# Host-side repacking of the input, output and modulation weights into per-load slabs, with the matching DMA loads, SBUF views and landing counts

A Trainium2 kernel in raw Bass, reviewed for correctness before it was run.

## The reference

~~~python
import math
import jax, jax.numpy as jnp
from jax import lax
import numpy as np
D_MODEL = 1024
BATCH = 1
SEQ = 1024
DEPTH = 2
DEC_BATCH = 8
DEC_SEQ = 16
PAST_LEN = 512
CHUNK = 64
QBLOCK = 128
EPS = 1e-6
NEG = -1e30
CONV_W = 256
CONV_K = 3
MLA_HEADS = 4
Q_LORA = 256
KV_LORA = 128
QK_NOPE = 128
QK_ROPE = 64
V_HEAD = 128
MLA_W = MLA_HEADS * V_HEAD
MLA_THETA = 10000.0
MLA_SCALE = (QK_NOPE + QK_ROPE) ** -0.5
SWA_HEADS = 4
SWA_KV_HEADS = 2
SWA_G = SWA_HEADS // SWA_KV_HEADS
SWA_HD = 64
SWA_W = SWA_HEADS * SWA_HD
WINDOW = 128
SWA_CACHE = WINDOW - CHUNK
SWA_THETA = 150000.0
D_MIX = CONV_W + MLA_W + SWA_W
IN_SIZES = (CONV_W, CONV_W, CONV_W, CONV_W,
            Q_LORA, KV_LORA, QK_ROPE, MLA_W,
            SWA_HEADS * SWA_HD, SWA_KV_HEADS * SWA_HD, SWA_KV_HEADS * SWA_HD, SWA_W)
D_IN = sum(IN_SIZES)
kernel_name = "hybrid_stream_conv_mla_swasink_step"
def _split_points():
    pts, acc = [], 0
    for s in IN_SIZES[:-1]:
        acc += s
        pts.append(acc)
    return pts
def rmsnorm(x, g):
    x32 = x.astype(jnp.float32)
    y = x32 * lax.rsqrt(jnp.mean(x32 * x32, axis=-1, keepdims=True) + EPS)
    return (y * g.astype(jnp.float32)).astype(x.dtype)
def rope(x, pos, theta):
    half = x.shape[-1] // 2
    inv = theta ** (-jnp.arange(half, dtype=jnp.float32) / half)
    ang = pos.astype(jnp.float32)[:, None] * inv[None, :]
    shape = (ang.shape[0],) + (1,) * (x.ndim - 3) + (half,)
    cos = jnp.cos(ang).reshape(shape)
    sin = jnp.sin(ang).reshape(shape)
    x1 = x[..., :half].astype(jnp.float32)
    x2 = x[..., half:].astype(jnp.float32)
    return jnp.concatenate([x1 * cos - x2 * sin, x1 * sin + x2 * cos], axis=-1).astype(x.dtype)
def causal_conv3(u, buf, w):
    T = u.shape[1]
    ua = jnp.concatenate([buf.astype(u.dtype), u], axis=1)
    y = w[0] * ua[:, 0:T] + w[1] * ua[:, 1:T + 1] + w[2] * ua[:, 2:T + 2]
    return y, ua[:, -(CONV_K - 1):]
def mla_attention(q_nope, q_rope, k_nope, k_rope, v, mask):
    s = (jnp.einsum('bqhd,bkhd->bhqk', q_nope, k_nope)
         + jnp.einsum('bqhd,bkd->bhqk', q_rope, k_rope)).astype(jnp.float32) * MLA_SCALE
    if mask is not None:
        s = jnp.where(mask[None, None], s, NEG)
    p = jax.nn.softmax(s, axis=-1)
    return jnp.einsum('bhqk,bkhd->bqhd', p.astype(v.dtype), v)
def sink_attention(q, k, v, sink, mask):
    s = jnp.einsum('bnqhgd,bnkhd->bnhgqk', q, k).astype(jnp.float32) * (q.shape[-1] ** -0.5)
    if mask is not None:
        s = jnp.where(mask[None, :, None, None], s, NEG)
    sk = sink.astype(jnp.float32).reshape(SWA_KV_HEADS, SWA_G)[None, None, :, :, None, None]
    m = jnp.maximum(jnp.max(s, axis=-1, keepdims=True), sk)
    p = jnp.exp(s - m)
    p = p / (jnp.sum(p, axis=-1, keepdims=True) + jnp.exp(sk - m))
    return jnp.einsum('bnhgqk,bnkhd->bnqhgd', p.astype(v.dtype), v)
def hybrid_layer(x, c, pos, norm_g, w_mod, b_mod, w_in, conv_w, q_norm_g, kv_norm_g,
                 w_uq, w_ukv, swa_sink, w_out, past):
    B, T, _ = x.shape
    mod = jax.nn.silu(c) @ w_mod + b_mod
    shift, scale, gate = jnp.split(mod, 3, axis=-1)
    h = rmsnorm(x, norm_g) * (1.0 + scale[:, None]) + shift[:, None]
    z = h @ w_in
    (cv_h, cv_b, cv_c, cv_g, m_q, m_kv, m_kr, m_g, s_q, s_k, s_v, s_g) = jnp.split(z, _split_points(), axis=-1)
    buf = jnp.zeros((B, CONV_K - 1, CONV_W), x.dtype) if past is None else past[0]
    cy, conv_state = causal_conv3(cv_c * cv_h, buf, conv_w)
    out_conv = cv_b * cy * jax.nn.silu(cv_g)
    cq = rmsnorm(m_q, q_norm_g)
    qm = (cq @ w_uq).reshape(B, T, MLA_HEADS, QK_NOPE + QK_ROPE)
    q_nope = qm[..., :QK_NOPE]
    q_rope = rope(qm[..., QK_NOPE:], pos, MLA_THETA)
    ckv = rmsnorm(m_kv, kv_norm_g)
    krope = rope(m_kr, pos, MLA_THETA)
    if past is None:
        ckv_all, kr_all = ckv, krope
    else:
        ckv_all = jnp.concatenate([past[1].astype(ckv.dtype), ckv], axis=1)
        kr_all = jnp.concatenate([past[2].astype(krope.dtype), krope], axis=1)
    kv = (ckv_all @ w_ukv).reshape(B, ckv_all.shape[1], MLA_HEADS, QK_NOPE + V_HEAD)
    k_nope, v_mla = kv[..., :QK_NOPE], kv[..., QK_NOPE:]
    if past is None:
        nb = T // QBLOCK
        qn_b = jnp.moveaxis(q_nope.reshape(B, nb, QBLOCK, MLA_HEADS, QK_NOPE), 1, 0)
        qr_b = jnp.moveaxis(q_rope.reshape(B, nb, QBLOCK, MLA_HEADS, QK_ROPE), 1, 0)
        key_chunk = jnp.arange(T) // CHUNK
        def one_block(args):
            qn, qr, i = args
            q_chunk = (i * QBLOCK + jnp.arange(QBLOCK)) // CHUNK
            mask = key_chunk[None, :] <= q_chunk[:, None]
            return mla_attention(qn, qr, k_nope, kr_all, v_mla, mask)
        o = lax.map(one_block, (qn_b, qr_b, jnp.arange(nb)))
        o_mla = jnp.moveaxis(o, 0, 1).reshape(B, T, MLA_W)
    else:
        o_mla = mla_attention(q_nope, q_rope, k_nope, kr_all, v_mla, None).reshape(B, T, MLA_W)
    out_mla = o_mla * jax.nn.silu(m_g)
    q = rope(s_q.reshape(B, T, SWA_HEADS, SWA_HD), pos, SWA_THETA)
    k = rope(s_k.reshape(B, T, SWA_KV_HEADS, SWA_HD), pos, SWA_THETA)
    v = s_v.reshape(B, T, SWA_KV_HEADS, SWA_HD)
    if past is None:
        nc = T // CHUNK
        qb = q.reshape(B, nc, CHUNK, SWA_KV_HEADS, SWA_G, SWA_HD)
        kc = k.reshape(B, nc, CHUNK, SWA_KV_HEADS, SWA_HD)
        vc = v.reshape(B, nc, CHUNK, SWA_KV_HEADS, SWA_HD)
        pad = ((0, 0), (1, 0), (0, 0), (0, 0), (0, 0))
        k_band = jnp.concatenate([jnp.pad(kc, pad)[:, :nc], kc], axis=2)
        v_band = jnp.concatenate([jnp.pad(vc, pad)[:, :nc], vc], axis=2)
        valid = (jnp.arange(nc)[:, None] > 0) | (jnp.arange(2 * CHUNK)[None, :] >= CHUNK)
        o_swa = sink_attention(qb, k_band, v_band, swa_sink, valid[:, None, :]).reshape(B, T, SWA_W)
        swa_k_state, swa_v_state = k[:, T - SWA_CACHE:], v[:, T - SWA_CACHE:]
    else:
        k_all = jnp.concatenate([past[3].astype(k.dtype), k], axis=1)[:, None]
        v_all = jnp.concatenate([past[4].astype(v.dtype), v], axis=1)[:, None]
        qb = q.reshape(B, 1, T, SWA_KV_HEADS, SWA_G, SWA_HD)
        o_swa = sink_attention(qb, k_all, v_all, swa_sink, None).reshape(B, T, SWA_W)
        swa_k_state, swa_v_state = k, v
    out_swa = o_swa * jax.nn.silu(s_g)
    out = jnp.concatenate([out_conv, out_mla, out_swa], axis=-1) @ w_out
    x = x + gate[:, None] * out
    return x, (conv_state, ckv, krope, swa_k_state, swa_v_state)
def setup_inputs(seed: int = 0) -> dict:
    key = jax.random.key(seed)
    ks = jax.random.split(key, 21)
    def nrm(k, shape, scale):
        return jax.random.normal(k, shape, jnp.float32) * scale
    return {
        "x_prompt": nrm(ks[0], (BATCH, SEQ, D_MODEL), 1.0),
        "x_sample": nrm(ks[1], (DEC_BATCH, DEC_SEQ, D_MODEL), 1.0),
        "c_prompt": nrm(ks[2], (BATCH, D_MODEL), 1.0),
        "c_sample": nrm(ks[3], (DEC_BATCH, D_MODEL), 1.0),
        "cache_conv": nrm(ks[4], (DEPTH, DEC_BATCH, CONV_K - 1, CONV_W), 1.0),
        "cache_mla_ckv": nrm(ks[5], (DEPTH, DEC_BATCH, PAST_LEN, KV_LORA), 1.0),
        "cache_mla_krope": nrm(ks[6], (DEPTH, DEC_BATCH, PAST_LEN, QK_ROPE), 1.0),
        "cache_swa_k": nrm(ks[7], (DEPTH, DEC_BATCH, SWA_CACHE, SWA_KV_HEADS, SWA_HD), 1.0),
        "cache_swa_v": nrm(ks[8], (DEPTH, DEC_BATCH, SWA_CACHE, SWA_KV_HEADS, SWA_HD), 1.0),
        "norm_g": 1.0 + nrm(ks[9], (DEPTH, D_MODEL), 0.05),
        "w_mod": nrm(ks[10], (DEPTH, D_MODEL, 3 * D_MODEL), D_MODEL ** -0.5),
        "b_mod": nrm(ks[11], (DEPTH, 3 * D_MODEL), 0.01),
        "w_in": nrm(ks[12], (DEPTH, D_MODEL, D_IN), D_MODEL ** -0.5),
        "conv_w": nrm(ks[13], (DEPTH, CONV_K, CONV_W), CONV_K ** -0.5),
        "q_norm_g": 1.0 + nrm(ks[14], (DEPTH, Q_LORA), 0.05),
        "kv_norm_g": 1.0 + nrm(ks[15], (DEPTH, KV_LORA), 0.05),
        "w_uq": nrm(ks[16], (DEPTH, Q_LORA, MLA_HEADS * (QK_NOPE + QK_ROPE)), Q_LORA ** -0.5),
        "w_ukv": nrm(ks[17], (DEPTH, KV_LORA, MLA_HEADS * (QK_NOPE + V_HEAD)), KV_LORA ** -0.5),
        "swa_sink": nrm(ks[18], (DEPTH, SWA_HEADS), 1.0),
        "w_out": nrm(ks[19], (DEPTH, D_MIX, D_MODEL), D_MIX ** -0.5),
        "final_norm_g": 1.0 + nrm(ks[20], (D_MODEL,), 0.05),
    }
def reference(x_prompt, x_sample, c_prompt, c_sample, cache_conv, cache_mla_ckv, cache_mla_krope,
              cache_swa_k, cache_swa_v, norm_g, w_mod, b_mod, w_in, conv_w, q_norm_g, kv_norm_g,
              w_uq, w_ukv, swa_sink, w_out, final_norm_g):
    past_len = cache_mla_ckv.shape[2]
    pos_p = jnp.arange(x_prompt.shape[1], dtype=jnp.int32)
    pos_s = past_len + jnp.arange(x_sample.shape[1], dtype=jnp.int32)
    xp, xs = x_prompt, x_sample
    st_p, st_s = [], []
    for i in range(DEPTH):
        xp, sp = hybrid_layer(xp, c_prompt, pos_p, norm_g[i], w_mod[i], b_mod[i], w_in[i], conv_w[i],
                              q_norm_g[i], kv_norm_g[i], w_uq[i], w_ukv[i], swa_sink[i], w_out[i], None)
        past = (cache_conv[i], cache_mla_ckv[i], cache_mla_krope[i], cache_swa_k[i], cache_swa_v[i])
        xs, ss = hybrid_layer(xs, c_sample, pos_s, norm_g[i], w_mod[i], b_mod[i], w_in[i], conv_w[i],
                              q_norm_g[i], kv_norm_g[i], w_uq[i], w_ukv[i], swa_sink[i], w_out[i], past)
        st_p.append(sp)
        st_s.append(ss)
    y_prompt = rmsnorm(xp, final_norm_g)
    y_sample = rmsnorm(xs, final_norm_g)
    conv_p = jnp.stack([s[0] for s in st_p])
    conv_s = jnp.stack([s[0] for s in st_s])
    ckv_p = jnp.stack([s[1] for s in st_p])
    ckv_s = jnp.stack([s[1] for s in st_s])
    kr_p = jnp.stack([s[2] for s in st_p])
    kr_s = jnp.stack([s[2] for s in st_s])
    sk_p = jnp.stack([s[3] for s in st_p])
    sk_s = jnp.stack([s[3] for s in st_s])
    sv_p = jnp.stack([s[4] for s in st_p])
    sv_s = jnp.stack([s[4] for s in st_s])
    return (y_prompt, y_sample, conv_p, conv_s, ckv_p, ckv_s, kr_p, kr_s, sk_p, sk_s, sv_p, sv_s)
_drawn_inputs = setup_inputs
def setup_inputs(seed=0):
    import zlib
    import numpy as np
    out = dict(_drawn_inputs(seed))
    spreads = {}
    factors = {'cache_mla_krope': 3.418, 'q_norm_g': 8.0, 'swa_sink': 8.0}
    for name, (base, spread) in spreads.items():
        noise = np.random.default_rng([zlib.crc32(name.encode()), seed]).standard_normal(out[name].shape)
        drawn = base * np.exp(spread * noise) if base else spread * noise
        out[name] = __import__('jax').numpy.asarray(drawn.astype(out[name].dtype))
    for name, factor in factors.items():
        out[name] = (out[name] * factor).astype(out[name].dtype)
    return out
~~~

## The kernel before

This version passed the check below.

Parts that the change does not touch are left out, as marked.

~~~python
import numpy as np
import concourse.bass as bass
from concourse import mybir
F32 = mybir.dt.float32
F32R = mybir.dt.float32r
BF16 = mybir.dt.bfloat16
ACT = mybir.ActivationFunctionType
ALU = mybir.AluOpType
AX = mybir.AxisListType
P = 128
D = 1024
KD = D // P
DEPTH = 2
SEQ, NB, TS = 1024, 8, 16
NTOK = SEQ + NB * TS
TILES = NTOK // P
ST = TILES - 1
PAST = 512
BLK = 384
NBLK = NTOK // BLK
D_IN = 2752
EPS = 1e-6
NEG = -1e30
HEADS = 4
MLA_SCALE = (128 + 64) ** -0.5
SWA_SCALE = 64 ** -0.5
CH = 64
CONVW = 256
KV_KR, Q_LAT, SK_SV, S_Q, S_G, M_G0, M_G1, CV_H, CV_C, CV_B, CV_G = range(11)
PAIRS = [(1280, 192), (1024, 256), (2240, 256), (1984, 256), (2496, 256), (1472, 256), (1728, 256),
         (0, 256), (512, 256), (256, 256), (768, 256)]
NIN, NOUT = 2 * len(PAIRS), KD
ORDER_B = (6, 7, 2, 3, 4, 5, 0, 1)
NSUM = NIN + 2 * NOUT
NSPLIT = NIN + NOUT + 2
TILES_A = 6
COLS_A = TILES_A * P
ACT_CHUNKS = [c for c in range(NIN) if c // 2 in (KV_KR, Q_LAT, S_Q, S_G, M_G0, M_G1, CV_G) or c == 2 * SK_SV]
SPLIT_AFTER = S_G + 1
N_SHIFT_SCALE, N_GATE = 8, 4
def plan_loads(last):
    loads = [("in", i) for i in range(2, len(PAIRS))] + [("uq", 0), ("ukv", 0)]
    loads += [("gate", i) for i in range(N_GATE)]
    loads += [] if last else [("next", i) for i in range(N_SHIFT_SCALE)]
    slots = [n % 2 for n in range(len(loads))]
    outs = [("out", i) for i in range(NOUT // 2)]
    slots += [(len(loads) + n) % 2 for n in range(len(outs))]
    loads += outs + [("again", 0)]
    slots.append(slots[-2])
    if not last:
        loads += [("after", 0), ("after", 1)]
        slots += [0, 1]
    landed, plan = [0, 0], {}
    for x, slot in zip(loads, slots):
        landed[slot] += 16 * {"out": 3, "again": 3}.get(x[0], 2 if x in (("in", CV_H), ("next", 0)) else 1)
        plan[x] = (slot, landed[slot])
    plan[("in", 0)], plan[("in", 1)] = (0, 0), (1, 0)
    return loads, plan, landed
V_G, V_BMOD, V_QG, V_KVG, V_CONV, V_ROWS = 0, 8, 32, 34, 35, 41
V_SINK = V_ROWS + 2 * 2 * NB
V_ALL = V_SINK + 2 * HEADS
SLOTS = 8
SPLIT_FROM = 3
PAIRS_S = NB // 2
def plan_attention():
    groups, job, unit = [], 0, 0
    def add(kind, idx, jobs, keys):
        nonlocal job, unit
        units = len(keys)
        groups.append(dict(kind=kind, idx=idx, jobs=list(range(job, job + jobs)), keys=keys,
                           units=list(range(unit, unit + units))))
        job += jobs
# ... lines 73 to 78 left out
GROUPS, NJOBS, NUNITS = plan_attention()
GROUP_OF = {j: g for g in GROUPS for j in g["jobs"]}
UNIT_OF = {n: g for g in GROUPS for n in g["units"]}
COPIER = [n % 2 for n in range(NUNITS)]
COPIES = [COPIER[:n + 1].count(COPIER[n]) for n in range(NUNITS)]
LAST = len(GROUPS) - 1
MOD_AT = {(1, 1): 0, (2, 1): 1, (3, 1): 2, (3, 3): 3, (4, 1): 4, (4, 3): 5, (5, 1): 6, (5, 3): 7, (6, 1): 8,
          (6, 4): 9, (7, 1): 10, (7, 4): 11}
LOCAL_FROM = 2 * CV_H - 2
OWN_KEYS = CH + TS
def slot_of(j):
    g = GROUP_OF[j]
    i = g["jobs"].index(j)
    if g["kind"] == "mla_p":
        return ((2, 3, 6, 7), (4, 5, 0, 1))[g["idx"] % 2][i]
    return 2 + g["idx"] % 2
SLOT_FREE = {}
# ... lines 96 to 98 left out
def plan_steps():
    steps, done, row = [], {"exp": -1, "norm": -1, "turn": -1, "scores": -1}, None
    def put(what, i):
        steps.append((what, i))
        if what in done:
            done[what] = i
# ... lines 105 to 113 left out
    def scores():
        g = GROUP_OF[done["scores"] + 1]
        if g["kind"] == "mla_p" and g["idx"] >= SPLIT_FROM and g["jobs"][0] == done["scores"] + 1:
            put("stack_q", g["idx"])
        put("scores", done["scores"] + 1)
# ... lines 119 to 126 left out
    for gi, g in enumerate(GROUPS):
# ... lines 128 to 135 left out
        for q, n in enumerate(units):
            if q == 0:
# ... lines 138 to 141 left out
                put("copy", n)
                if gi and GROUPS[gi - 1]["kind"] == "mla_p":
                    put("up", gi - 1)
            else:
# ... lines 146 to 176 left out
STEPS = plan_steps()
N_STORES = 5
DVE_STEPS, ACT_STEPS = 196, 50
class Signal:
    def __init__(self, nc, name, per, first=0):
        self.sem, self.per, self.name, self.first = nc.alloc_semaphore(name), per, name, first
    def at(self, layer, k):
        return layer * self.per + k + self.first
class Lane:
    def __init__(self, eng, layer, own=None):
        self.eng, self.layer, self.own, self.count = eng, layer, own, {}
    def link(self, ins, sig=None):
        sig = sig or self.own
        ins.then_inc(sig.sem, 1)
        begun = sig.per - sig.first if self.layer == -1 else 0
        self.count[sig.name] = self.count.get(sig.name, begun) + 1
        self.eng.wait_ge(sig.sem, sig.at(self.layer, self.count[sig.name]))
def build(nc, io):
    H_AT, X_AT, G_AT, RAW_AT, SPL_AT, TAB_AT, ZT_AT, SM_AT = (
        0, 73728, 115200, 152064, 168448, 184832, 194048, 203424)
    base = -(-nc.sbuf_base // 32) * 32
    def at(name, off, shape, dt=F32):
        return nc.alloc_sbuf_tensor_at(name, shape, dt, offset=base + off)
    h_hi = at("h_hi", H_AT, [P, KD, NTOK], F32R)
    h_lo = at("h_lo", H_AT + 36864, [P, KD, NTOK], F32R)
    scaled = at("scaled", H_AT + 36864, [P, KD, NTOK])
    x = at("x", X_AT, [P, KD, NTOK])
    vectors = at("vectors", X_AT + 36864, [P, V_ALL])
    cq = at("cq", X_AT, [P, 2, NTOK])
    ckvT = at("ckvT", X_AT + 9216, [P, NTOK])
    ckv = at("ckv", X_AT + 13824, [P, TILES, P])
    krT = at("krT", X_AT + 18432, [P, NTOK])
    sqT = at("sqT", X_AT + 23040, [P, 2, NTOK])
    skT = at("skT", X_AT + 32256, [P, NTOK])
    sv = at("sv", X_AT + 36864, [P, TILES, P])
    ckv_c = [at(f"ckv_c{i}", a, [P, 2, 4, P]) for i, a in enumerate((X_AT, X_AT + 32256, H_AT + 24576, H_AT + 28672))]
    mix = at("mix", G_AT, [P, KD, NTOK])
    tok = at("tok", G_AT, [P, TILES, D])
    raw = at("raw", RAW_AT, [P, 2, KD, 256])
    w_hi = [at(f"w_hi{s}", SPL_AT + 8192 * s, [P, KD, P], F32R) for s in range(2)]
    w_lo = [at(f"w_lo{s}", SPL_AT + 8192 * s + 4096, [P, KD, P], F32R) for s in range(2)]
    for s in range(4):
        w_hi.append(at(f"w_hi{2 + s}", G_AT + 8192 * s, [P, KD, P], F32R))
        w_lo.append(at(f"w_lo{2 + s}", G_AT + 8192 * s + 4096, [P, KD, P], F32R))
    sq_a = [at(f"sq_a{i}", ZT_AT + 3072 * i, [P, COLS_A]) for i in range(3)]
    sq_b = [at(f"sq_b{i}", a, [P, BLK]) for i, a in enumerate((G_AT + 32768, G_AT + 34304, X_AT + 38400))]
    tmp_s = at("tmp_s", G_AT + 35840, [P, P])
    ytok = at("ytok", H_AT, [P, 2, KD, NTOK])
    w_uqr = at("w_uqr", RAW_AT + 8192, [P, 2, 2 * P])
    modrow0 = at("modrow0", H_AT + 34816, [P, 2, 256])
    modrow = at("modrow", H_AT + 72704, [P, 256])
    w_uv = at("w_uv", ZT_AT + 4608, [P, HEADS, P])
    w_qkT = at("w_qkT", RAW_AT, [P, HEADS, 3 * P])
# ... lines 230 to 238 left out
    UW = 2 + SEQ + NB * (TS + 2)
    u = at("u", ZT_AT, [P, 2, UW])
    mq = at("mq", SPL_AT, [P, 2, HEADS, P])
    probs_lo = at("probs_lo", H_AT, [P, 6, 1024])
    probs_hi = at("probs_hi", X_AT + 23040, [P, 2, 1024])
    qa = at("qa", H_AT + 24576, [P, HEADS, NTOK])
    qr = at("qr", H_AT + 43008, [P, 2, NTOK])
    pT = at("pT", H_AT + 52224, [P, 3, 512])
    oL = at("oL", H_AT + 58368, [P, 2, HEADS, P])
    ckvT_c = [at(f"ckvT_c{i}", a, [P, 2, 512])
              for i, a in enumerate((H_AT + 62464, H_AT + 66560, H_AT + 32768, H_AT + 36864))]
    krT_c = [at(f"krT_c{i}", a, [P, 512])
             for i, a in enumerate((X_AT + 4096, X_AT + 6144, H_AT + 43008, H_AT + 45056))]
    sk_s = at("sk_s", X_AT + 32256, [P, NB, OWN_KEYS])
    sq_s = at("sq_s", X_AT + 17408, [P, NB, 2 * TS])
# ... lines 254 to 258 left out
    def sm(name, shape, dt=F32):
        size = int(np.prod(shape[1:])) * (2 if dt == BF16 else 4)
        t = at(name, small[0], shape, dt)
        small[0] += -(-size // 32) * 32
# ... lines 263 to 288 left out
    assert base + small[0] <= nc.sbuf_usable_end, (base + small[0], nc.sbuf_usable_end)
    ckv_hi = at("ckv_hi", TAB_AT, [P, NTOK], F32R)
    ckv_lo = at("ckv_lo", TAB_AT + 4608, [P, NTOK], F32R)
    kr_hi = at("kr_hi", SPL_AT, [P, NTOK], F32R)
    kr_lo = at("kr_lo", SPL_AT + 4608, [P, NTOK], F32R)
    qa_hi = [at(f"qa_hi{i}", a, [P, HEADS, P], F32R) for i, a in enumerate((ZT_AT, X_AT + 36864))]
    qa_lo = [at(f"qa_lo{i}", a, [P, HEADS, P], F32R) for i, a in enumerate((ZT_AT + 6656, X_AT + 38912))]
    qst = [at(f"qst{i}", a, [P, 2, 2, P], F32R) for i, a in enumerate((SPL_AT + 9216, H_AT + 70656))]
    qr_lo = at("qr_lo", SPL_AT + 11264, [P, 2, P], F32R)
    masks_f = at("masks_f", ZT_AT, [8, masks.shape[1]])
    own8, block_mask, half_rows, band_mask = masks[:, 0:P], masks[:, P:2 * P], masks[:, 2 * P:3 * P], masks[:, 3 * P:]
    psum = nc.alloc_psum_tensor("psum", [P, 8, 512], F32)
    modw = [[at(f"modw{half}{i}", H_AT + 18432 * half + 36864 * i, [P, 4, 2, 512]) for i in range(2)] for half in range(2)]
    xT = nc.dram_tensor("xT_scratch", (P, KD, NTOK), F32).ap()
    def sg(name, per=0, first=0):
        return Signal(nc, name, per, first)
    plans = {last: plan_loads(last) for last in (False, True)}
    w_in = [sg(f"weights_landed{s}", plans[False][2][s], 16) for s in range(2)]
    vec_in = sg("vectors_landed", 16, 16)
    tab_in = sg("rope_table_landed", 16 * 3, 16)
    sws_in = sg("sample_local_keys_and_values_landed", 16 * (3 + NB))
    svh_in = sg("swa_values_half_a_tile_early_landed", 64)
    mlc_in = [sg(f"mla_cache_landed{b}", 16 * 3) for b in range(PAIRS_S)]
    x_in = [sg(f"residual_landed{s}", 16) for s in range(2)]
    x_out_a = sg("residual_blocks_0_1_stored", 16 * KD, 16)
# ... lines 314 to 322 left out
    scaled_x = sg("x_scaled", 2 * NBLK, 4)
    gate_mm = sg("gate_summed", N_GATE)
    row_c = sg("modulation_row_copied", N_GATE + N_SHIFT_SCALE)
    row_T = sg("modulation_row_turned", N_GATE + N_SHIFT_SCALE)
    gate_c = sg("gate_copied", N_GATE)
    next_mm = sg("next_modulation_summed", N_SHIFT_SCALE)
    next_c = sg("next_modulation_copied", N_SHIFT_SCALE)
    mod_v = sg("modulation_ready", 1, 1)
    h_smp = sg("h_sample_modulated", 2)
# ... lines 332 to 388 left out
    s_tok = [sg(f"tokens_landed{i}") for i in range(3)]
    s_modw = [[sg(f"first_modulation_landed{half}{i}") for i in range(2)] for half in range(2)]
    s_ssq = sg("token_squares_summed")
    s_row = sg("first_modulation_rows_summed")
# ... lines 393 to 411 left out
    def blk(n):
        return slice(n * BLK, (n + 1) * BLK)
    def spread(ap, n):
        return ap.unsqueeze(2).broadcast_to([ap.shape[0], ap.shape[1], n])
    def tile(t):
        return slice(t * P, (t + 1) * P)
    def y_bank(t, half):
        return (0, 1, 3, 4, 6, 7)[2 * (t - TILES_A) + half] if t >= TILES_A else (0, 1, 3, 4)[(2 * t + half) % 4]
    def y_half(t, half):
        return ytok[:, half, t, 0:512] if t < KD else ytok[:, half, 0, 512:1024]
    HALVES = (slice(0, 64), slice(64, 128))
    QUADS = [(0, 32), (32, 0), (64, 96), (96, 64)]
    def w_slot(c):
        return c % 2 if c < NIN else (0, 1, 2, 3, 4, 5, 0, 1, 2, 3)[c - NIN]
    def w_views(c, last, load=None):
        if c >= NIN:
            k = c - NIN
            s = plans[last][1][("out", k // 2) if k < NOUT else ("again", 0)]
            src = raw[:, s[0], :, (c % 2) * P:(c % 2 + 1) * P]
            return s, src, lambda w: w[:, :, :]
        pair = c // 2
        s = plans[last][1][load or ("in", pair)]
        r = raw[:, s[0], :, :]
        if pair == KV_KR and c % 2 == 1:
            src = r[:, :, 128:192].unsqueeze(2).broadcast_to([P, KD, 2, 64])
            return s, src, lambda w: w[:, :, :].rearrange("p k (a d) -> p k a d", a=2)
        if pair in (S_Q, S_G):
            g = c % 2
            src = r.rearrange("p k (a g d) -> p k g a d", a=2, g=2)[:, :, g]
            return s, src, lambda w: w[:, :, :].rearrange("p k (a d) -> p k a d", a=2)
        return s, r[:, :, (c % 2) * P:(c % 2 + 1) * P], lambda w: w[:, :, :]
    def job_width(j):
        g = GROUP_OF[j]
        return P * len(g["keys"]) if g["kind"] == "mla_p" else 640
    def s_view(j):
        return psum[:, 2 * (j % 2):2 * (j % 2) + 2, :].rearrange("p a b -> p (a b)")[:, 0:job_width(j)]
    def probs(j):
        s = slot_of(j)
        return probs_lo[:, s, :] if s < 6 else probs_hi[:, s - 6, :]
    def p_view(j):
        return probs(j)[:, 0:job_width(j)]
# ... lines 453 to 455 left out
    with nc.Block() as block:
        @block.sync
        def _(sp):
            sp.dma_start(ident[:], io["c_ident"]).then_inc(s_const.sem, 16)
            sp.dma_start(masks_f[:], io["c_masks"]).then_inc(s_const.sem, 16)
            sp.dma_start(crow[0:1, :], io["c_prompt"]).then_inc(s_c.sem, 16)
            sp.dma_start(crow[1:1 + NB, :], io["c_sample"]).then_inc(s_c.sem, 16)
            xp = io["x_prompt"].rearrange("b (t p) d -> p (b t) d", p=P)
            for i, (a, b) in enumerate(((0, 4), (4, 8))):
                sp.dma_start(tok[:, a:b, :], xp[:, a:b, :]).then_inc(s_tok[i].sem, 16)
            sp.dma_start(tok[:, ST, :], io["x_sample"].rearrange("b t d -> (b t) d")).then_inc(s_tok[2].sem, 16)
            def load_pair(layer, i, slot):
                c0, w = PAIRS[i]
                src = io["w_in"][layer].rearrange("(k p) n -> p k n", p=P)[:, :, c0:c0 + w]
                for ks in ((slice(4, 8), slice(0, 4)) if i == CV_H else (slice(0, KD),)):
                    sp.dma_start(raw[:, slot, ks, 0:w], src[:, ks]).then_inc(w_in[slot].sem, 16)
            def load_vectors(layer):
                sp.dma_start(vectors[:], io["vectors"][layer]).then_inc(vec_in.sem, 16)
            load_vectors(0)
            for half in range(2):
                src = io["w_mod"][0].rearrange("(k p) n -> p k n", p=P)
                for i in range(2):
                    for a in range(2):
                        at_ = D * a + 512 * half
                        sp.dma_start(modw[half][i][:, :, a, :], src[:, 4 * i:4 * i + 4, at_:at_ + 512])\
                            .then_inc(s_modw[half][i].sem, 16)
                load_pair(0, half, half)
            sp.dma_start(tab[:], io["c_rope"][0]).then_inc(tab_in.sem, 16)
            sp.wait_ge(s_xa.sem, TILES)
            sp.wait_ge(s_xv.sem, TILES)
            sp.dma_start(xT[:, :, 0:COLS_A], x[:, :, 0:COLS_A]).then_inc(x_out_a.sem, 16)
            sp.dma_start(xT[:, :, COLS_A:], x[:, :, COLS_A:]).then_inc(x_out_b.sem, 16)
            def layer(L, last):
                lane = Lane(sp, L)
                loads, plan, _ = plans[last]
                def free(x):
                    kind, i = x
                    if kind in ("in", "out", "again"):
                        sp.wait_ge(lo_w.sem, lo_w.at(lane.layer, 2 * i + {"in": 0, "out": NIN, "again": NIN + NOUT}[kind]))
                    elif kind == "uq":
                        sp.wait_ge(qr_mm.sem, qr_mm.at(lane.layer, 2 * NBLK))
                    elif kind == "ukv":
                        sp.wait_ge(mq_mm.sem, mq_mm.at(lane.layer, 2))
                    elif kind == "gate":
                        sp.wait_ge(gate_mm.sem, gate_mm.at(lane.layer, i + 1))
                    else:
                        sp.wait_ge(next_mm.sem, next_mm.at(lane.layer, i + 1))
                def load(x):
                    kind, i = x
                    slot = plan[x][0]
                    before = [y for y in [("in", 0), ("in", 1)] + loads[:loads.index(x)] if plan[y][0] == slot][-1]
                    free(before)
                    sem = w_in[slot].sem
                    if kind in ("gate", "next"):
                        lm, col = (L, 2 * D + 256 * i) if kind == "gate" else (L + 1, 256 * i)
                        src = io["w_mod"][lm].rearrange("(k p) n -> p k n", p=P)[:, :, col:col + 256]
                        for ks in ((slice(4, 8), slice(0, 4)) if col == 0 else (slice(0, KD),)):
                            sp.dma_start(raw[:, slot, ks], src[:, ks]).then_inc(sem, 16)
                    elif kind == "in":
                        load_pair(L, i, slot)
                    elif kind == "after":
                        load_pair(L + 1, i, slot)
                    elif kind == "ukv":
                        sp.dma_start(w_qkT[:], io["w_qkT"][L]).then_inc(sem, 16)
                    elif kind == "uq":
                        sp.dma_start(w_uqr[:], io["w_uqr"][L]).then_inc(sem, 16)
                    else:
                        cols = slice(256 * i, 256 * i + 256)
                        src = io["w_out"][L, 0:768].rearrange("(k p) n -> p k n", p=P)[:, :, cols]
                        for kv in range(2):
                            src2 = io["w_out"][L, 768 + 128 * kv:896 + 128 * kv].rearrange(
                                "(g p) n -> p g n", g=2)[:, :, cols]
                            sp.dma_start(raw[HALVES[kv], slot, 6:8, :], src2).then_inc(sem, 16)
                        sp.dma_start(raw[:, slot, 0:6, :], src).then_inc(sem, 16)
                def rope_table(which, used):
                    sp.wait_ge(roped.sem, roped.at(lane.layer, used))
                    sp.dma_start(tab[:], io["c_rope"][which]).then_inc(tab_in.sem, 16)
                def cache(b):
                    if b == 0:
                        sp.wait_ge(qa_mm.sem, qa_mm.at(lane.layer, HEADS * NBLK))
                    elif b == 1:
                        sp.wait_ge(outs.sem, outs.at(lane.layer, 16 * N_STORES))
                    else:
                        sp.wait_ge(q_lo.sem, q_lo.at(lane.layer, ST - SPLIT_FROM))
                    sp.dma_start(ckvT_c[b][:], io["cache_mla_ckvT"][L, b]).then_inc(mlc_in[b].sem, 16)
                    sp.dma_start(krT_c[b][:], io["cache_mla_kropeT"][L, b]).then_inc(mlc_in[b].sem, 16)
                    sp.dma_start(ckv_c[b][:], io["cache_mla_ckv"][L, b]).then_inc(mlc_in[b].sem, 16)
                for x_ in loads[:len(PAIRS) - 2]:
                    load(x_)
                    if x_ == ("in", S_Q):
                        rope_table(1, 1)
                    elif x_ == ("in", CV_H):
                        sp.wait_ge(svt_c.sem, svt_c.at(lane.layer, 3))
                        for i, w in enumerate((4, 3)):
# ... lines 550 to 572 left out
                sp.dma_start(w_uv[:], io["w_uv"][L]).then_inc(w_uv_in.sem, 16)
                when = {("gate", r) if r < N_GATE else ("next", r - N_GATE): gi + q / 16 for (gi, q), r in MOD_AT.items()}
                when.update({("uq", 0): -2, ("ukv", 0): -3})
                todo = [(at_, cache, b) for b, at_ in enumerate((-1, -0.9, ST - 2.7, ST - 2.7))]
                for x_ in [x for x in loads if x[0] in ("gate", "next") or x in (("out", 0), ("out", 1))]:
                    slot = plan[x_][0]
                    before = [y for y in loads[:loads.index(x_)] if plan[y][0] == slot][-1]
                    todo.append((when[before], load, x_))
                for _, do, what in sorted(todo, key=lambda e: e[0]):
                    do(what)
                load(("out", 2))
# ... lines 584 to 589 left out
                if last:
                    sp.dma_start(fing[:], io["final_norm_g"].unsqueeze(0).broadcast_to([P, D])).then_inc(s_fing.sem, 16)
                    load(("again", 0))
                    return
                load_vectors(L + 1)
                load(("again", 0))
                sp.dma_start(tab[:], io["c_rope"][0]).then_inc(tab_in.sem, 16)
                for k in range(KD):
# ... lines 598 to 609 left out
            for t in range(TILES):
                sp.wait_ge(s_yv.sem, 2 * t + 2)
                dst = (io["y_sample"].rearrange("b t d -> (b t) d") if t == ST
                       else io["y_prompt"][0, tile(t), :])
                src = ytok[:, :, t, 0:512] if t < KD else ytok[:, :, 0, 512:1024]
                sp.dma_start(dst.rearrange("p (a c) -> p a c", a=2), src).then_inc(s_out.sem, 16)
            sp.wait_ge(s_out.sem, 16 * TILES)
            sp.wait_ge(outs.sem, outs.at(DEPTH, 0))
# ... lines 618 to 662 left out
        def _(pe):
# ... lines 664 to 724 left out
            mm.then_inc(s_cT.sem, 1)
            pe.wait_ge(s_cT.sem, 2)
            before = Lane(pe, -1)
            pe.wait_ge(s_xa.sem, TILES)
            pe.wait_ge(s_xv.sem, TILES)
            strips = ident[:].rearrange("p (i c) -> p i c", c=32)[:, :, 0:1 + NB]
            for half in range(2):
                for k in range(KD):
                    if k % 4 == 0:
                        pe.wait_ge(s_modw[half][k // 4].sem, 32)
                    for i in range(4):
                        mm = pe.matmul(psum[32 * i:32 * i + 32, half, 0:256], cT[:, k, :],
                                       modw[half][k // 4][:, k % 4, i // 2, 256 * (i % 2):256 * (i % 2) + 256],
                                       start=(k == 0), stop=(k == KD - 1))
                mm.then_inc(s_row.sem, 1)
                if half == 0:
                    x_spread(before, 0)
                    x_spread(before, 1)
                pe.wait_ge(s_rowc.sem, half + 1)
                for j in range(2):
                    mm = pe.matmul(psum[:, 4 + half, 4 * (1 + NB) * j:4 * (1 + NB) * (j + 1)].rearrange("p (i c) -> p i c", i=4),
                                   modrow0[:, half, tile(j)], strips, start=True, stop=True)
                mm.then_inc(s_mod.sem, 1)
            pe.sem_inc(z_done.sem, 1)
            def layer(L, last):
                lane = Lane(pe, L)
                plan = plans[last][1]
                def modulation(kind, i, sig):
                    s, count = plan[(kind, i)]
                    pe.wait_ge(w_in[s].sem, w_in[s].at(lane.layer, count))
                    for k in range(KD):
                        strip = slice(32 * (k % 4), 32 * (k % 4) + 32)
                        mm = pe.matmul(psum[strip, 7, 0:256], cT[:, k, :], raw[:, s, k, :],
                                       start=(k < 4), stop=(k >= 4))
                    mm.then_inc(sig.sem, 1)
                def products(w, blocks, ks):
                    for n, bank in blocks:
                        for k in ks:
                            for i, (w_, h) in enumerate(((w_hi[w], h_hi), (w_lo[w], h_hi), (w_hi[w], h_lo))):
                                mm = pe.matmul(psum[:, bank, 0:BLK], w_[:, k, :], h[:, k, blk(n)],
# ... lines 765 to 770 left out
                HALF_K = (range(0, 4), range(4, 8))
# ... lines 772 to 853 left out
                def local_scores(t):
# ... lines 855 to 859 left out
                    if t == ST:
                        pe.wait_ge(sws_in.sem, sws_in.at(lane.layer, 16 * (3 + NB)))
                        pe.wait_ge(own_k.sem, own_k.at(lane.layer, 1))
                        for b in range(NB):
                            i, strip = b // 4, slice(32 * (b % 4), 32 * (b % 4) + 32)
                            for kv, half in enumerate(HALVES):
                                mm = pe.matmul(local_s[strip, kv, P * i:P * i + OWN_KEYS],
                                               sq_s[half, b, :], sk_s[half, b, :],
                                               start=True, stop=True)
                    for i in range(2 if t < ST else 0):
                        for a in range(2):
                            first = t * P - CH if t and a == 0 else t * P
                            w = P if t or a else CH
                            q = slice(t * P + CH * a, t * P + CH * a + CH)
                            for kv, half in enumerate(HALVES):
                                to = local_s[HALVES[a], kv, P * i:P * i + P]
                                mm = pe.matmul(to[:, 0:w], sqT[half, i, q], skT[half, first:first + w],
                                               start=True, stop=True)
# ... lines 878 to 917 left out
                def query_weights(k):
                    if k == 0:
                        s, count = plan[("ukv", 0)]
                        pe.wait_ge(w_in[s].sem, w_in[s].at(lane.layer, count))
                    pe.wait_ge(turn_c.sem, turn_c.at(lane.layer, 2 + k))
                    for h in range(HEADS):
# ... lines 924 to 946 left out
                s_uq, count = plan[("uq", 0)]
                pe.wait_ge(w_in[s_uq].sem, w_in[s_uq].at(lane.layer, count))
                def q_rope(m):
                    n, j = divmod(m, 2)
# ... lines 951 to 1121 left out
        def _(act):
# ... lines 1123 to 1154 left out
            for k in range(3):
                square_b(before, k, k)
            act.wait_ge(w_in[0].sem, w_in[0].at(0, 0))
            for c in range(2):
                _, src, view = w_views(c, False)
# ... lines 1160 to 1168 left out
            def layer(L, last):
                lane = Lane(act, L, act_step)
                def split_w(c, load=None):
                    (s, count), src, view = w_views(c, last, load)
                    act.wait_ge(w_in[s].sem, w_in[s].at(lane.layer, count))
                    lane.link(act.activation(view(w_hi[w_slot(c)]), src, ACT.Copy), hi_w)
                def rotate(src, pick, sig):
                    for i, (a, b) in enumerate(QUADS):
                        ins = act.activation(pick(rot[a:a + 32, :]), src[b:b + 32], ACT.Copy)
# ... lines 1178 to 1378 left out
        def _(dve):
# ... lines 1380 to 1383 left out
            for strip in range(2, 4):
                dve.wait_ge(s_pick.sem, strip - 1)
                dve.tensor_tensor(pick[:], pick[:], ident[:, 32 * strip:32 * strip + 1 + NB], ALU.add)\
                    .then_inc(s_pick.sem, 1)
# ... lines 1388 to 1430 left out
            def x_scale(lane, n, half):
# ... lines 1432 to 1439 left out
                if n == NBLK - 1:
# ... lines 1441 to 1446 left out
                    lane.link(dve.tensor_tensor(xs, xs, each(mod[:, 0, ks, 1:]), ALU.add), h_smp)
            def lo(lane, n, half, src, count):
                ks = slice(4 * half, 4 * half + 4)
                dve.wait_ge(hi_h.sem, hi_h.at(lane.layer, count))
# ... lines 1451 to 1487 left out
            def layer(L, last):
# ... lines 1489 to 1534 left out
                for c in range(NIN):
# ... lines 1536 to 1555 left out
                    elif pair in (KV_KR, SK_SV, S_Q):
                        dve.wait_ge(tab_in.sem, tab_in.at(lane.layer, 0 if pair == KV_KR else 16))
                        out = {KV_KR: krT[:], SK_SV: skT[:], S_Q: sqT[:, j, :]}[pair]
                        tt(b3(out), z, b3(tab[:, 0, :]), ALU.mult, sig=z_dve)
# ... lines 1560 to 1658 left out
                for what, i in STEPS:
# ... lines 1660 to 1683 left out
                    elif what == "up":
                        n_uv += 1
                        dve.wait_ge(uv_mm.sem, uv_mm.at(lane.layer, n_uv))
                        gate_mla(n_uv - 1)
                    elif what == "mod" and (i < N_GATE or not last):
                        if i < N_GATE:
                            dve.wait_ge(gate_mm.sem, gate_mm.at(lane.layer, i + 1))
                        else:
                            dve.wait_ge(next_mm.sem, next_mm.at(lane.layer, i - N_GATE + 1))
                        cp(modrow[:], psum[:, 7, 0:256], sig=row_c)
                    elif what == "modT" and (i < N_GATE or not last):
                        turned_rows += 1
                        dve.wait_ge(row_T.sem, row_T.at(lane.layer, turned_rows))
                        sums = psum[:, 7, 0:2 * (1 + NB)].rearrange("p (k c) -> p k c", k=2)
                        if i < N_GATE:
                            m = i
                            tt(mod[:, 2, 2 * m:2 * m + 2], sums,
                               spread(vec[:, V_BMOD + 16 + 2 * m:V_BMOD + 18 + 2 * m], 1 + NB), ALU.add, sig=gate_c)
                        else:
                            m = i - N_GATE
                            cp(mod[:, m // 4, 2 * (m % 4):2 * (m % 4) + 2], sums, sig=next_c)
                for n in range(NBLK):
# ... lines 1706 to 1782 left out
_OUTS = [("y_prompt", (1, 1024, 1024)), ("y_sample", (8, 16, 1024)),
         ("conv_stateT", (2, 128, 2, 18)), ("mla_ckvT", (2, 128, 1152)), ("mla_kropeT", (2, 64, 1152)),
         ("swa_kT", (2, 128, 192)), ("swa_v", (2, 128, 2, 128))]
_INS = ["x_prompt", "x_sample", "c_prompt", "c_sample", "cache_conv", "cache_mla_ckv", "cache_mla_krope",
        "cache_swa_k", "cache_swa_v", "norm_g", "w_mod", "b_mod", "w_in", "conv_w", "q_norm_g", "kv_norm_g",
        "w_uq", "w_ukv", "swa_sink", "w_out", "final_norm_g"]
def constants():
    masks = np.zeros((NB, 3 * P + CH), np.float32)
    for b in range(NB):
        own = np.arange(P) // TS == b
        masks[b, 0:P] = own
        masks[b, P:2 * P] = np.where(own, 0, NEG)
    masks[0, 2 * P:2 * P + CH] = 1
    masks[1, 2 * P + CH:3 * P] = 1
    masks[0, 3 * P:] = NEG
    pos = np.concatenate([np.arange(1024), np.tile(512 + np.arange(16), 8)]).astype(np.float32)
    rope = np.zeros((2, 128, 2, 1152), np.float32)
    for i, theta in enumerate((10000.0, 150000.0)):
        inv = np.float32(theta) ** (-np.arange(32, dtype=np.float32) / np.float32(32))
        ang = (pos[None, :] * inv[:, None]).astype(np.float32)
        cos, sin = np.cos(ang), np.sin(ang)
        rope[i, :, 0] = np.tile(cos, (4, 1))
        rope[i, :, 1] = np.concatenate([-sin, sin, -sin, sin])
    return {"c_ident": np.eye(128, dtype=np.float32), "c_masks": masks,
            "c_rope": rope}
def kernel(**inputs):
# ... lines 1809 to 1811 left out
    arrays, io = {}, {}
    named = {n: np.ascontiguousarray(inputs[n]) for n in _INS}
    ckv, kr = (named.pop(n).reshape(DEPTH, PAIRS_S, 2, PAST, -1) for n in ("cache_mla_ckv", "cache_mla_krope"))
    named["cache_mla_ckvT"] = np.ascontiguousarray(ckv.transpose(0, 1, 4, 2, 3))
    named["cache_mla_ckv"] = np.ascontiguousarray(ckv.reshape(DEPTH, PAIRS_S, 2, 4, P, P).transpose(0, 1, 4, 2, 3, 5))
    named["cache_mla_kropeT"] = np.ascontiguousarray(kr.transpose(0, 1, 2, 4, 3).reshape(DEPTH, PAIRS_S, P, PAST))
    sk = named.pop("cache_swa_k").transpose(0, 3, 4, 1, 2).reshape(DEPTH, P, NB, CH)
    named["cache_swa_kT"] = np.pad(sk, ((0, 0), (0, 0), (0, 0), (0, TS)))
    named["cache_swa_v"] = np.ascontiguousarray(named["cache_swa_v"].reshape(DEPTH, 2, 4, CH, P).transpose(0, 1, 3, 2, 4))
    w_uq, w_ukv = named.pop("w_uq").reshape(DEPTH, 2, P, HEADS, 192), named.pop("w_ukv").reshape(DEPTH, P, HEADS, 256)
    named["w_uqr"] = np.ascontiguousarray(w_uq[..., P:].transpose(0, 2, 1, 3, 4).reshape(DEPTH, P, 2, 2 * P))
    named["w_uv"] = np.ascontiguousarray(w_ukv[..., P:])
    named["w_qkT"] = np.concatenate([w_ukv[..., :P].transpose(0, 3, 2, 1),
                                     w_uq[..., :P].transpose(0, 4, 3, 1, 2).reshape(DEPTH, P, HEADS, 2 * P)], axis=3)
    rows = [named.pop(n).reshape(DEPTH, -1, P) for n in ("norm_g", "b_mod", "q_norm_g", "kv_norm_g", "conv_w")]
    rows.append(named.pop("cache_conv").reshape(DEPTH, 2 * NB, 2, P).transpose(0, 2, 1, 3).reshape(DEPTH, 4 * NB, P))
    sink = named.pop("swa_sink")
    rows.append(np.broadcast_to(sink[:, :, None], (DEPTH, HEADS, P)))
    rows.append(np.tile(np.repeat(sink.reshape(DEPTH, 2, 1, 2), 2, axis=2).repeat(TS, axis=3), (1, 1, 1, 4))
                .reshape(DEPTH, HEADS, P))
    named["vectors"] = np.ascontiguousarray(np.concatenate(rows, axis=1).transpose(0, 2, 1))
    named.update(constants())
    for name, a in named.items():
        arrays[f"in_{name}"] = a
        io[name] = nc.dram_tensor(f"in_{name}", a.shape, mybir.dt.from_np(a.dtype), kind="ExternalInput").ap()
    for name, shape in _OUTS:
        io[name] = nc.dram_tensor(f"out_{name}", shape, F32, kind="ExternalOutput").ap()
# ... lines 1839 to 1843 left out
    return (got["y_prompt"], got["y_sample"],
            state[:, 0:2].reshape(DEPTH, 1, 2, CONVW), state[:, 2:].reshape(DEPTH, NB, 2, CONVW),
            ckv[:, None, 0:SEQ], ckv[:, SEQ:].reshape(*sample, P),
            kr[:, None, 0:SEQ], kr[:, SEQ:].reshape(*sample, 64),
            sk[:, 0:CH].reshape(DEPTH, 1, CH, 2, 64), sk[:, CH:].reshape(*sample, 2, 64),
            sv[:, CH:, 0].reshape(DEPTH, 1, CH, 2, 64), sv[:, :, 1].reshape(*sample, 2, 64))
~~~

## The change

Each streamed weight block becomes one DMA that reads a contiguous run per partition, instead of one to three strided DMAs. The host lays `w_in`, `w_mod` and `w_out` out as `[block, partition, k*n]`, including the head swap for `S_Q`/`S_G` and the half-head interleave for the last two `w_out` row groups. The kernel views `raw` as `flat` for the loads and derives the `(k n)` views from the width of each pair. Every load then adds exactly 16 to its slot's semaphore.

~~~diff
--- before.py
+++ after.py
@@ -51,9 +51,9 @@
         loads += [("after", 0), ("after", 1)]
         slots += [0, 1]
     landed, plan = [0, 0], {}
     for x, slot in zip(loads, slots):
-        landed[slot] += 16 * {"out": 3, "again": 3}.get(x[0], 2 if x in (("in", CV_H), ("next", 0)) else 1)
+        landed[slot] += 16
         plan[x] = (slot, landed[slot])
     plan[("in", 0)], plan[("in", 1)] = (0, 0), (1, 0)
     return loads, plan, landed
 V_G, V_BMOD, V_QG, V_KVG, V_CONV, V_ROWS = 0, 8, 32, 34, 35, 41
@@ -212,8 +212,9 @@
     ckv_c = [at(f"ckv_c{i}", a, [P, 2, 4, P]) for i, a in enumerate((X_AT, X_AT + 32256, H_AT + 24576, H_AT + 28672))]
     mix = at("mix", G_AT, [P, KD, NTOK])
     tok = at("tok", G_AT, [P, TILES, D])
     raw = at("raw", RAW_AT, [P, 2, KD, 256])
+    flat = raw[:, :, :, :].rearrange("p s k n -> p s (k n)")
     w_hi = [at(f"w_hi{s}", SPL_AT + 8192 * s, [P, KD, P], F32R) for s in range(2)]
     w_lo = [at(f"w_lo{s}", SPL_AT + 8192 * s + 4096, [P, KD, P], F32R) for s in range(2)]
     for s in range(4):
         w_hi.append(at(f"w_hi{2 + s}", G_AT + 8192 * s, [P, KD, P], F32R))
@@ -297,9 +298,9 @@
     qr_lo = at("qr_lo", SPL_AT + 11264, [P, 2, P], F32R)
     masks_f = at("masks_f", ZT_AT, [8, masks.shape[1]])
     own8, block_mask, half_rows, band_mask = masks[:, 0:P], masks[:, P:2 * P], masks[:, 2 * P:3 * P], masks[:, 3 * P:]
     psum = nc.alloc_psum_tensor("psum", [P, 8, 512], F32)
-    modw = [[at(f"modw{half}{i}", H_AT + 18432 * half + 36864 * i, [P, 4, 2, 512]) for i in range(2)] for half in range(2)]
+    modw = [[at(f"modw{half}{i}", H_AT + 18432 * half + 36864 * i, [P, 4, 4, 256]) for i in range(2)] for half in range(2)]
     xT = nc.dram_tensor("xT_scratch", (P, KD, NTOK), F32).ap()
     def sg(name, per=0, first=0):
         return Signal(nc, name, per, first)
     plans = {last: plan_loads(last) for last in (False, True)}
@@ -430,15 +431,12 @@
             src = raw[:, s[0], :, (c % 2) * P:(c % 2 + 1) * P]
             return s, src, lambda w: w[:, :, :]
         pair = c // 2
         s = plans[last][1][load or ("in", pair)]
-        r = raw[:, s[0], :, :]
+        w = PAIRS[pair][1]
+        r = flat[:, s[0], 0:KD * w].rearrange("p (k n) -> p k n", n=w)
         if pair == KV_KR and c % 2 == 1:
             src = r[:, :, 128:192].unsqueeze(2).broadcast_to([P, KD, 2, 64])
-            return s, src, lambda w: w[:, :, :].rearrange("p k (a d) -> p k a d", a=2)
-        if pair in (S_Q, S_G):
-            g = c % 2
-            src = r.rearrange("p k (a g d) -> p k g a d", a=2, g=2)[:, :, g]
             return s, src, lambda w: w[:, :, :].rearrange("p k (a d) -> p k a d", a=2)
         return s, r[:, :, (c % 2) * P:(c % 2 + 1) * P], lambda w: w[:, :, :]
     def job_width(j):
         g = GROUP_OF[j]
@@ -464,22 +462,19 @@
             for i, (a, b) in enumerate(((0, 4), (4, 8))):
                 sp.dma_start(tok[:, a:b, :], xp[:, a:b, :]).then_inc(s_tok[i].sem, 16)
             sp.dma_start(tok[:, ST, :], io["x_sample"].rearrange("b t d -> (b t) d")).then_inc(s_tok[2].sem, 16)
             def load_pair(layer, i, slot):
-                c0, w = PAIRS[i]
-                src = io["w_in"][layer].rearrange("(k p) n -> p k n", p=P)[:, :, c0:c0 + w]
-                for ks in ((slice(4, 8), slice(0, 4)) if i == CV_H else (slice(0, KD),)):
-                    sp.dma_start(raw[:, slot, ks, 0:w], src[:, ks]).then_inc(w_in[slot].sem, 16)
+                w = KD * PAIRS[i][1]
+                sp.dma_start(flat[:, slot, 0:w], io["w_in"][layer, i, :, 0:w]).then_inc(w_in[slot].sem, 16)
             def load_vectors(layer):
                 sp.dma_start(vectors[:], io["vectors"][layer]).then_inc(vec_in.sem, 16)
             load_vectors(0)
             for half in range(2):
-                src = io["w_mod"][0].rearrange("(k p) n -> p k n", p=P)
                 for i in range(2):
                     for a in range(2):
-                        at_ = D * a + 512 * half
-                        sp.dma_start(modw[half][i][:, :, a, :], src[:, 4 * i:4 * i + 4, at_:at_ + 512])\
-                            .then_inc(s_modw[half][i].sem, 16)
+                        src = io["w_mod"][0, 4 * a + 2 * half:4 * a + 2 * half + 2, :, 1024 * i:1024 * i + 1024]
+                        sp.dma_start(modw[half][i][:, 2 * a:2 * a + 2].rearrange("p b k n -> p b (k n)"),
+                                     src.rearrange("b p n -> p b n")).then_inc(s_modw[half][i].sem, 16)
                 load_pair(0, half, half)
             sp.dma_start(tab[:], io["c_rope"][0]).then_inc(tab_in.sem, 16)
             sp.wait_ge(s_xa.sem, TILES)
             sp.wait_ge(s_xv.sem, TILES)
@@ -506,12 +501,10 @@
                     before = [y for y in [("in", 0), ("in", 1)] + loads[:loads.index(x)] if plan[y][0] == slot][-1]
                     free(before)
                     sem = w_in[slot].sem
                     if kind in ("gate", "next"):
-                        lm, col = (L, 2 * D + 256 * i) if kind == "gate" else (L + 1, 256 * i)
-                        src = io["w_mod"][lm].rearrange("(k p) n -> p k n", p=P)[:, :, col:col + 256]
-                        for ks in ((slice(4, 8), slice(0, 4)) if col == 0 else (slice(0, KD),)):
-                            sp.dma_start(raw[:, slot, ks], src[:, ks]).then_inc(sem, 16)
+                        lm, strip = (L, N_SHIFT_SCALE + i) if kind == "gate" else (L + 1, i)
+                        sp.dma_start(flat[:, slot], io["w_mod"][lm, strip]).then_inc(sem, 16)
                     elif kind == "in":
                         load_pair(L, i, slot)
                     elif kind == "after":
                         load_pair(L + 1, i, slot)
@@ -519,15 +512,9 @@
                         sp.dma_start(w_qkT[:], io["w_qkT"][L]).then_inc(sem, 16)
                     elif kind == "uq":
                         sp.dma_start(w_uqr[:], io["w_uqr"][L]).then_inc(sem, 16)
                     else:
-                        cols = slice(256 * i, 256 * i + 256)
-                        src = io["w_out"][L, 0:768].rearrange("(k p) n -> p k n", p=P)[:, :, cols]
-                        for kv in range(2):
-                            src2 = io["w_out"][L, 768 + 128 * kv:896 + 128 * kv].rearrange(
-                                "(g p) n -> p g n", g=2)[:, :, cols]
-                            sp.dma_start(raw[HALVES[kv], slot, 6:8, :], src2).then_inc(sem, 16)
-                        sp.dma_start(raw[:, slot, 0:6, :], src).then_inc(sem, 16)
+                        sp.dma_start(flat[:, slot], io["w_out"][L, i]).then_inc(sem, 16)
                 def rope_table(which, used):
                     sp.wait_ge(roped.sem, roped.at(lane.layer, used))
                     sp.dma_start(tab[:], io["c_rope"][which]).then_inc(tab_in.sem, 16)
                 def cache(b):
@@ -733,9 +720,9 @@
                     if k % 4 == 0:
                         pe.wait_ge(s_modw[half][k // 4].sem, 32)
                     for i in range(4):
                         mm = pe.matmul(psum[32 * i:32 * i + 32, half, 0:256], cT[:, k, :],
-                                       modw[half][k // 4][:, k % 4, i // 2, 256 * (i % 2):256 * (i % 2) + 256],
+                                       modw[half][k // 4][:, i, k % 4, :],
                                        start=(k == 0), stop=(k == KD - 1))
                 mm.then_inc(s_row.sem, 1)
                 if half == 0:
                     x_spread(before, 0)
@@ -1822,8 +1809,23 @@
     named["w_uqr"] = np.ascontiguousarray(w_uq[..., P:].transpose(0, 2, 1, 3, 4).reshape(DEPTH, P, 2, 2 * P))
     named["w_uv"] = np.ascontiguousarray(w_ukv[..., P:])
     named["w_qkT"] = np.concatenate([w_ukv[..., :P].transpose(0, 3, 2, 1),
                                      w_uq[..., :P].transpose(0, 4, 3, 1, 2).reshape(DEPTH, P, HEADS, 2 * P)], axis=3)
+    def slabs(w, n):
+        w = w.reshape(DEPTH, KD, P, n, 256).transpose(0, 3, 2, 1, 4)
+        return np.ascontiguousarray(w.reshape(DEPTH, n, P, KD * 256))
+    named["w_mod"] = slabs(named["w_mod"], N_GATE + N_SHIFT_SCALE)
+    w_out = named["w_out"].reshape(DEPTH, KD, P, D)
+    local = w_out[:, 6:8].reshape(DEPTH, 2, 2, 64, D).transpose(0, 2, 1, 3, 4).reshape(DEPTH, 2, P, D)
+    named["w_out"] = slabs(np.concatenate([w_out[:, 0:6], local], axis=1), N_GATE)
+    w_in = named.pop("w_in")
+    pairs = []
+    for i, (c0, w) in enumerate(PAIRS):
+        cols = w_in[:, :, c0:c0 + w].reshape(DEPTH, KD, P, w)
+        if i in (S_Q, S_G):
+            cols = cols.reshape(DEPTH, KD, P, 2, 2, 64).swapaxes(3, 4).reshape(DEPTH, KD, P, w)
+        pairs.append(np.pad(cols.transpose(0, 2, 1, 3).reshape(DEPTH, P, KD * w), ((0, 0), (0, 0), (0, KD * (256 - w)))))
+    named["w_in"] = np.stack(pairs, axis=1)
     rows = [named.pop(n).reshape(DEPTH, -1, P) for n in ("norm_g", "b_mod", "q_norm_g", "kv_norm_g", "conv_w")]
     rows.append(named.pop("cache_conv").reshape(DEPTH, 2 * NB, 2, P).transpose(0, 2, 1, 3).reshape(DEPTH, 4 * NB, P))
     sink = named.pop("swa_sink")
     rows.append(np.broadcast_to(sink[:, :, None], (DEPTH, HEADS, P)))
~~~

## The check

The check is the build for the chip, then a run in the instruction-level simulator with its race detector on. The run must end, and the outputs must be finite and agree with the reference within bounds. The ways it can end:

A. it passes
B. a data race: two accesses to the same memory (SBUF, PSUM or DRAM) that nothing orders, a PSUM bank conflict among them
C. a semaphore race: a wait that different increments can meet, or an increment or clear that is not ordered with a wait and can change what the wait sees
D. deadlock or hang: instructions wait on each other for ever, whether the build finds the cycle, the simulator stops, or the run times out
E. NaN or inf turns up in an output or on the way
F. wrong values: finite, but they differ from the reference by more than the check allows
G. a read of memory that was never written or still holds another tile's data, or an access out of bounds
H. the build refuses the kernel: no space, an operand or instruction that the hardware rules do not allow, or a check of the builder such as low-precision accumulation
I. the chip stops the program with an error

## The review, before the run

**Landing counts.** This is the riskiest part, because a stale count either hangs or lets a read run early. `landed[slot] += 16` now applies to every load.

- `load_pair`, `gate`/`next`, `uq`, `ukv` and `out`/`again` each issue one `dma_start(...).then_inc(sem, 16)`. `after` goes through `load_pair`.
- The removed factors (3 for `out`/`again`, 2 for `CV_H` and `("next", 0)`) match removed loops one for one.
- `w_in` takes `per` from `plans[False][2][s]` with `first` 16. The two prologue loads supply that 16, so `at(0, 0)` is 16.
- At layer 1, `at(1, 0)` is `per + 16`, reached when the `("after", s)` load lands. It is the last load on its slot.
- The visible waits, in `split_w`, `modulation`, `query_weights`, the `uq` wait and the scalar prologue's `w_in[0].at(0, 0)`, all use the plan's full count. None waits for part of a load.

**Slot reuse.** `free(before)` is untouched and still holds each load until the previous occupant of the slot is consumed. Two loads on one semaphore are therefore never in flight together, which is the hazard the Trainium skill's "DMA: Bandwidth & Descriptors" page gives for a shared semaphore. The old `CV_H` halves had no wait between them, so merging them removes no ordering.

**First modulation.**
- `modw` goes from `[P, 4, 2, 512]` to `[P, 4, 4, 256]`. Both are 16384 bytes at the same offsets, so `modw[1][0]` still ends at `modrow0` (`H_AT + 34816`).
- The source strips `4a + 2*half` and the next cover columns `1024a + 512*half` onward, as before. The slice `1024*i : 1024*i+1024` is k = 4i..4i+3.
- The matmul's `[:, i, k % 4, :]` with i = 2a + sub equals the old `[k % 4, i // 2, 256*(i % 2)...]`.
- Two DMAs per `(half, i)` still make 32 for `pe.wait_ge(..., 32)`.

**Gate and next strips.** 3072 / 256 = 12 strips. Strip `N_SHIFT_SCALE + i` starts at column 2048 + 256i and strip i at 256i. A slab is `(k n)` with n = 256, so `raw[:, s, k, :]` in `modulation` still picks the right rows.

**`w_in` layout.**
- Row k*128 + p becomes partition p, run k.
- For `KV_KR`, w is 192: 1536 floats land contiguously, and `w_views` reads them with `n=w`. Chunk 0 reads 0:128 and chunk 1 reads 128:192 of each 192-wide run. The last index is 1535, so no unwritten byte is read and the host padding is never loaded.
- For `S_Q`/`S_G`, the old view took `(a g d) -> g a d`. The host's `swapaxes(3, 4)` gives g*128 + a*64 + d, so chunk g = `c % 2` is `(a d)`, which the dropped special case wrote into `w_hi`.
- The `load` argument for `after` still uses `pair = c // 2`, so the width is right there too.

**`w_out` layout.** The old loads put row 768 + 128kv + 64g + p on partition 64kv + p, k = 6 + g. The host reshape `(kv, g, 64)` with transpose `(0, 2, 1, 3, 4)` gives k = 6 + g and partition 64kv + p. `slabs(..., N_GATE)` uses 4, equal to `NOUT // 2`. `("again", 0)` reads slab 0, as before.

**Aliases and build rules.** `flat` covers the same bytes as `raw`. `w_qkT` (6144 bytes, slot 0) and `w_uqr` (2048 bytes, slot 1) keep their places and ordering. The new loads write at most 8 KiB per partition, less than the rope table's 9216 bytes. Their shapes match on both sides, and the inner `w` in `w_views` does not clash with the lambda's parameter. Dtypes stay float32.

**Numerics.** The same values reach the same split and matmul order, so results should match the old version.

**Least trusted place.** The least trusted place is omitted code that might use `raw`, `io["w_in"]` or the four-dimensional `S_Q`/`S_G` source without `w_views`. The DVE low-part split is the likely candidate; every visible consumer agrees with the new layout.

A 93%, B 1%, C 1%, D 1%, E 0.5%, F 2%, G 0.5%, H 1%, I 0%

Forecast: A.

## The result

The version passed the check. It also gave the right result on a Trainium2 chip.

## An earlier try

An earlier version of this change read memory that it had not written, or went out of bounds:

~~~text
RuntimeError: Attempt to read data for sbuf tensor raw_67 (id: 24) accessed memory that's potentially conflicting with
  - raw_flat_68 (line 199, 
~~~

From that version to this one:

~~~diff
--- before.py
+++ after.py
@@ -207,19 +207,19 @@
     ckv = at("ckv", X_AT + 13824, [P, TILES, P])
     krT = at("krT", X_AT + 18432, [P, NTOK])
     sqT = at("sqT", X_AT + 23040, [P, 2, NTOK])
     skT = at("skT", X_AT + 32256, [P, NTOK])
     sv = at("sv", X_AT + 36864, [P, TILES, P])
     ckv_c = [at(f"ckv_c{i}", a, [P, 2, 4, P]) for i, a in enumerate((X_AT, X_AT + 32256, H_AT + 24576, H_AT + 28672))]
     mix = at("mix", G_AT, [P, KD, NTOK])
     tok = at("tok", G_AT, [P, TILES, D])
     raw = at("raw", RAW_AT, [P, 2, KD, 256])
-    flat = at("raw_flat", RAW_AT, [P, 2, KD * 256])
+    flat = raw[:, :, :, :].rearrange("p s k n -> p s (k n)")
     w_hi = [at(f"w_hi{s}", SPL_AT + 8192 * s, [P, KD, P], F32R) for s in range(2)]
     w_lo = [at(f"w_lo{s}", SPL_AT + 8192 * s + 4096, [P, KD, P], F32R) for s in range(2)]
     for s in range(4):
         w_hi.append(at(f"w_hi{2 + s}", G_AT + 8192 * s, [P, KD, P], F32R))
         w_lo.append(at(f"w_lo{2 + s}", G_AT + 8192 * s + 4096, [P, KD, P], F32R))
     sq_a = [at(f"sq_a{i}", ZT_AT + 3072 * i, [P, COLS_A]) for i in range(3)]
     sq_b = [at(f"sq_b{i}", a, [P, BLK]) for i, a in enumerate((G_AT + 32768, G_AT + 34304, X_AT + 38400))]
     tmp_s = at("tmp_s", G_AT + 35840, [P, P])
     ytok = at("ytok", H_AT, [P, 2, KD, NTOK])
~~~

## Which parts matter

Each of these was run through the same check:

- the change without its part at lines 434 to 471 (from `r = raw[:, s[0], :, :]`) of the kernel before: was refused by the build ("ValueError: Input dims and shape must have the same length. input_dims = [["k", "p"], ["n"]], input_shape = [11, 128, 2048] /   line 1846, in kernel: build(nc, io) /   line 458, in build: @block.sync")
- the change without its part at lines 476 to 481 (from `src = io["w_mod"][0].rearrange("(k p) n -> p k n", p=P)`) of the kernel before: was refused by the build ("ValueError: Input dims and shape must have the same length. input_dims = [["k", "p"], ["n"]], input_shape = [12, 128, 2048] /   line 1842, in kernel: build(nc, io) /   line 455, in build: @block.sync")
- the change without its part at lines 510 to 529 (from `lm, col = (L, 2 * D + 256 * i) if kind == "gate" else (L + 1, 256 * i)`) of the kernel before: was refused by the build ("ValueError: Input dims and shape must have the same length. input_dims = [["k", "p"], ["n"]], input_shape = [12, 128, 2048] /   line 455, in build: @block.sync /   line 603, in _: layer(L, False)")

## Why

The most fragile place is the second name for the weight buffer. The version that passed has `flat = raw[:, :, :, :].rearrange("p s k n -> p s (k n)")`, a view of the tensor `raw`. The earlier try allocated `flat = at("raw_flat", RAW_AT, [P, 2, KD * 256])`, a separate tensor over the same bytes. That line is the only difference between the two, and the try stopped with "Attempt to read data for sbuf tensor raw_67 (id: 24) accessed memory that's potentially conflicting with", naming `raw_flat_68`.

The offsets and sizes were the same in both. What differed was which tensor the bytes belonged to. Loads wrote through `flat`, while `modulation` reads `raw[:, s, k, :]` and `w_views` reads `raw[:, s[0], :, ...]` for the output weights. The printed message is cut off and does not say which of these reads stopped first. `w_uqr` and `w_qkT` also lie over `raw`. Their loads write those tensors under their own names, and the readers are in lines not shown.

The landing counts hold by arithmetic. With `landed[slot] += 16` and `last` false, each slot takes 15 loads:
- Slot 0 takes 12 of the first 23 loads, two `out` loads and one `after`.
- Slot 1 takes 11 of the first 23, two `out` loads, `again` and one `after`.

Both therefore reach 240. The prologue load gives the `first` of 16, so layer 1's `at(1, 0)` is 256, which is 16 + 240. Every load issues exactly one `then_inc(..., 16)`. Keeping the old factor of 3 for `out` would make waits ask for increments that no DMA supplies, a hang (not run).

The order on a slot is unchanged. `free(before)` makes the sync engine wait until the previous occupant is consumed, and the readers shown wait for the full count, for example `pe.wait_ge(w_in[s].sem, w_in[s].at(lane.layer, count))`. Only one load per slot is in flight, so a count cannot be filled by another load. The Trainium skill's "DMA: Bandwidth & Descriptors" page warns of that when two transfers share a semaphore.

The layouts agree between host and kernel:
- `KV_KR` is packed at width 192 and read with `n=w`. A view fixed at 256 would read past the 1536 loaded floats and pick wrong columns (not run).
- `S_Q` and `S_G` use `swapaxes(3, 4)` on the host, so the plain slice `(c % 2) * P` gives one `g` with both `a` halves. Without the swap, heads would mix (not run).
- `w_out` rows 768 + 128kv + 64g + p go to partition 64kv + p and k = 6 + g, as the removed loads placed them.
- `modw` index `[:, i, k % 4, :]` with i = 2a + sub names the same columns as the old index.

Each of the three parts, left out in turn, was refused with "Input dims and shape must have the same length": the old two-dimensional rearrange met a slab such as `[11, 128, 2048]`. Those runs show, for `w_in` and `w_mod`, that the host packing and the kernel loads must change together; the third run stopped on a `w_mod` shape, so it does not show what the old `w_out` load would have done. They stop at the build, so they say nothing about permutations or counts. No run isolates the count change, the head swap or the `modw` index; for those, the evidence is the pass and the arithmetic above.

## On a chip

This version gave the right result on a Trainium2 chip, so the values are settled there for the inputs that were used. Whether the longer contiguous reads make the loads faster is not shown by anything printed.

## The review in hindsight

The forecast was right. The deciding steps were the match of increments against removed loops ("The removed factors ... match removed loops one for one"), the check that layer 1's base is reached by the `after` load, and the index work for the `S_Q`/`S_G` swap, the 192-wide pair, `w_out` and `modw`.

One step was too weak for what it had to carry: "`flat` covers the same bytes as `raw`." That sentence is equally true of the earlier try, which failed. The fact that separates the two is that `flat` is built by `raw[:, :, :, :].rearrange(...)`, so writes through `flat` and reads through `raw` belong to one tensor. The line was in the change, and its form, a view and not an `at(...)` allocation, would have closed the point.

The comparison of the loads with "the rope table's 9216 bytes" shows that an unchanged load already moves a longer run per partition; it says nothing of the space for `raw`, which the 16384 bytes between `RAW_AT` and `SPL_AT` bound. The least trusted place was put in code that is left out, while the earlier try shows the sharper risk was this alias.

## What to carry to other kernels

When a buffer is written in one shape and read in another, derive the second shape as a view of the same tensor: the run with a separate allocation over the same bytes was stopped at a read through the other name. When several DMAs per load are merged into one, recount the increments per slot over the whole loop, including the base that the next layer starts from. When the host repacks an array, change every load of it in the same step; here the build refused old-form loads of `w_in` and `w_mod` for their shape, which tests dimensions only and not the order of the values.
